# A change to a kernel

A Trainium2 kernel in Tile for eight cores. Each change is traced through the code before it is run; then its result is given, and at the end why.

## The reference

~~~python
import math
import jax, jax.numpy as jnp
from jax import lax
import numpy as np
D_MODEL = 2048
BATCH = 1
SEQ = 512
DEPTH = 1
CHUNK = 64
CONV_WIDTH = D_MODEL
CONV_K = 3
SSM_WIDTH = D_MODEL // 2
SSM_GROUP = 16
SSM_GROUPS = SSM_WIDTH // SSM_GROUP
SSM_STATE = 64
DT_MIN = 0.001
DT_MAX = 0.1
RMS_EPS = 1e-6
_SIZES = (CONV_WIDTH, CONV_WIDTH, CONV_WIDTH, CONV_WIDTH,
          SSM_WIDTH, SSM_WIDTH,
          D_MODEL, D_MODEL)
N_IN = int(sum(_SIZES))
SPLITS = tuple(int(s) for s in np.cumsum(_SIZES)[:-1])
kernel_name = "hybrid_conv_s5_gated_encoder"
def rmsnorm(x, g):
    x32 = x.astype(jnp.float32)
    y = x32 * lax.rsqrt(jnp.mean(x32 * x32, axis=-1, keepdims=True) + RMS_EPS)
    return (y * g.astype(jnp.float32)).astype(x.dtype)
def causal_depthwise_conv(v, w):
    L = v.shape[1]
    vp = jnp.pad(v, ((0, 0), (CONV_K - 1, 0), (0, 0)))
    out = w[0] * vp[:, 0:L]
    for k in range(1, CONV_K):
        out = out + w[k] * vp[:, k:k + L]
    return out
def s5_scan(u, a_re, a_im, log_dt, b_re, b_im, c_re, c_im, d_skip):
    bsz, L, _ = u.shape
    f32 = jnp.float32
    ug = u.astype(f32).reshape(bsz, L, SSM_GROUPS, SSM_GROUP)
    lam = lax.complex(a_re.astype(f32), a_im.astype(f32))
    dt = jnp.exp(log_dt.astype(f32))[:, None]
    lam_bar = jnp.exp(lam * dt)
    b = lax.complex(b_re.astype(f32), b_im.astype(f32))
    b_bar = ((lam_bar - 1.0) / lam)[..., None] * b
    bu = jnp.einsum('gpc,blgc->blgp', b_bar, ug.astype(jnp.complex64))
    a = jnp.broadcast_to(lam_bar, bu.shape)
    def combine(e1, e2):
        a1, h1 = e1
        a2, h2 = e2
        return a1 * a2, a2 * h1 + h2
    _, h = lax.associative_scan(combine, (a, bu), axis=1)
    c = lax.complex(c_re.astype(f32), c_im.astype(f32))
    y = jnp.einsum('gcp,blgp->blgc', c, h).real + d_skip.astype(f32) * ug
    return y.reshape(bsz, L, SSM_WIDTH)
def hybrid_layer(x, norm_g, w_in, conv_w, w_out_a, a_re, a_im, log_dt, b_re, b_im,
                 c_re, c_im, d_skip, w_glu, b_glu, w_out_b, w_o):
    h = rmsnorm(x, norm_g)
    proj = jnp.einsum('bld,dn->bln', h, w_in)
    v, bg, cg, za, u, zb, ga, gb = jnp.split(proj, SPLITS, axis=-1)
    ya = bg * causal_depthwise_conv(cg * v, conv_w)
    ya = jnp.einsum('blc,cd->bld', ya * jax.nn.silu(za), w_out_a)
    yb = jax.nn.gelu(s5_scan(u, a_re, a_im, log_dt, b_re, b_im, c_re, c_im, d_skip))
    yb = yb * jax.nn.sigmoid(jnp.einsum('blc,ce->ble', yb, w_glu.astype(jnp.float32))
                             + b_glu.astype(jnp.float32))
    yb = yb.astype(x.dtype)
    yb = jnp.einsum('blc,cd->bld', yb * jax.nn.silu(zb), w_out_b)
    m = jax.nn.sigmoid(ga) * ya + jax.nn.sigmoid(gb) * yb
    return x + jnp.einsum('bld,de->ble', m, w_o)
def setup_float32(seed: int = 0) -> dict:
    key = jax.random.key(0)
    ks = jax.random.split(key, 20)
    f32 = jnp.float32
    n = lambda k, shape, s: jax.random.normal(k, shape, f32) * s
    res_scale = 1.0 / math.sqrt(2.0 * DEPTH)
    G, P, c = SSM_GROUPS, SSM_STATE, SSM_GROUP
    a_im_base = math.pi * jnp.arange(P, dtype=f32)
    return {
        "x": n(ks[0], (BATCH, SEQ, D_MODEL), 1.0),
        "norm_g": 1.0 + n(ks[1], (DEPTH, D_MODEL), 0.02),
        "w_in": n(ks[2], (DEPTH, D_MODEL, N_IN), D_MODEL ** -0.5),
        "conv_w": n(ks[3], (DEPTH, CONV_K, CONV_WIDTH), CONV_K ** -0.5),
        "w_out_a": n(ks[4], (DEPTH, CONV_WIDTH, D_MODEL), CONV_WIDTH ** -0.5),
        "a_re": -0.5 + n(ks[5], (DEPTH, G, P), 0.01),
        "a_im": a_im_base + n(ks[6], (DEPTH, G, P), 0.01),
        "log_dt": jax.random.uniform(ks[7], (DEPTH, G), f32,
                                     math.log(DT_MIN), math.log(DT_MAX)),
        "b_re": n(ks[8], (DEPTH, G, P, c), (2.0 * c) ** -0.5),
        "b_im": n(ks[9], (DEPTH, G, P, c), (2.0 * c) ** -0.5),
        "c_re": n(ks[10], (DEPTH, G, c, P), (2.0 * P) ** -0.5),
        "c_im": n(ks[11], (DEPTH, G, c, P), (2.0 * P) ** -0.5),
        "d_skip": n(ks[12], (DEPTH, G, c), 1.0),
        "w_glu": n(ks[13], (DEPTH, SSM_WIDTH, SSM_WIDTH), SSM_WIDTH ** -0.5),
        "b_glu": n(ks[14], (DEPTH, SSM_WIDTH), 0.02),
        "w_out_b": n(ks[15], (DEPTH, SSM_WIDTH, D_MODEL), SSM_WIDTH ** -0.5),
        "w_o": n(ks[16], (DEPTH, D_MODEL, D_MODEL), D_MODEL ** -0.5 * res_scale),
        "final_g": 1.0 + n(ks[17], (D_MODEL,), 0.02),
    }
def reference_float32(x, norm_g, w_in, conv_w, w_out_a, a_re, a_im, log_dt, b_re, b_im,
              c_re, c_im, d_skip, w_glu, b_glu, w_out_b, w_o, final_g):
    for i in range(DEPTH):
        x = hybrid_layer(x, norm_g[i], w_in[i], conv_w[i], w_out_a[i], a_re[i], a_im[i],
                         log_dt[i], b_re[i], b_im[i], c_re[i], c_im[i], d_skip[i],
                         w_glu[i], b_glu[i], w_out_b[i], w_o[i])
    return rmsnorm(x, final_g)
_drawn_inputs = setup_float32
def setup_float32(seed=0):
    import zlib
    import numpy as np
    out = dict(_drawn_inputs(seed))
    spreads = {}
    factors = {'norm_g': 5.742,
     'a_re': 64.0,
     'a_im': 64.0,
     'log_dt': 64.0,
     'b_re': 64.0,
     'b_im': 64.0,
     'c_re': 64.0,
     'c_im': 64.0,
     'b_glu': 200.0,
     'final_g': 22.465,
     'd_skip': 4.719,
     'w_glu': 6.535,
     'w_out_b': 4.125}
    for name, (base, spread) in spreads.items():
        noise = np.random.default_rng([zlib.crc32(name.encode()), seed]).standard_normal(out[name].shape)
        drawn = base * np.exp(spread * noise) if base else spread * noise
        out[name] = __import__('jax').numpy.asarray(drawn.astype(out[name].dtype))
    for name, factor in factors.items():
        out[name] = (out[name] * factor).astype(out[name].dtype)
    return out
def setup_inputs():
    return {k: jnp.asarray(v).astype(jnp.bfloat16) for k, v in setup_float32(0).items()}
def reference(**inputs):
    out = reference_float32(**{k: v.astype(jnp.float32) for k, v in inputs.items()})
    return jax.tree.map(lambda v: v.astype(jnp.bfloat16), out)
~~~

## The kernel

This version passes the check below. Parts that the changes do not touch are left out, as marked.

~~~python
import math
import concourse.bass as bass
from concourse import mybir
from concourse.masks import make_identity
# ... lines 5 to 10 stand in the diff
ALL = ("core_a", "core_b", "hbm")
GROUPS = [list(range(8))]
MAGIC = 12582912.0
TWO_PI = 6.2831849
EPS = 1e-6
NL = 6
NP = (16 - NL) // 2
def input_shard_spec():
    return {
        "conv_w": (None, None, ALL),
        "w_out_a": (None, None, ALL),
        "a_re": (None, ALL, None),
        "a_im": (None, ALL, None),
        "log_dt": (None, ALL),
        "b_re": (None, ALL, None, None),
        "b_im": (None, ALL, None, None),
        "c_re": (None, ALL, None, None),
        "c_im": (None, ALL, None, None),
        "d_skip": (None, ALL, None),
# ... lines 30 to 35 stand in the diff
    V, S, P, T = nc.vector, nc.scalar, nc.gpsimd, nc.tensor
# ... lines 37 to 58 stand in the diff
            xv = x.rearrange("(j t) d -> j t d", t=4)
            w_in = ins["w_in"][0].rearrange("(k p) n -> p k n", p=128)
            rows = sb.tile([128, 128], BF, name="rows")
# ... lines 62 to 68 stand in the diff
            wu, wz = wuz[:].rearrange("p (a k) n -> p a (k n)", a=2)[:, 0].rearrange("p (k n) -> p k n", n=128), \
                wuz[:].rearrange("p (a k) n -> p a (k n)", a=2)[:, 1].rearrange("p (k n) -> p k n", n=128)
            V.memset(rows[:], 0.0)
            S.dma_start(out=xl[:, :, 0:256], in_=xv[:, :, 0:256])
            S.dma_start(out=rows[0:16, :], in_=ins["norm_g"][0].rearrange("(k p) -> k p", p=128))
            pid = nc.sync.partition_id()
            nc.sync.dma_start(out=xw, in_=x[bass.ds(pid * 64, 64), :].rearrange("(j t) d -> t j d", t=4))
            def load_x(c):
                return nc.sync.dma_start(out=xl[:, :, c * 256:(c + 1) * 256], in_=xv[:, :, c * 256:(c + 1) * 256])
            def load_a(c):
                ks = slice(c * 4, (c + 1) * 4)
                i1 = nc.sync.dma_start(out=wv[:, ks, :], in_=w_in[:, ks, bass.ds(pid * 256, 256)])
                nc.sync.dma_start(out=wcg[:, ks, :], in_=w_in[:, ks, bass.ds(pid * 256 + 4096, 256)])
                if c == 0:
                    load_x(1)
                    load_x(2)
                nc.sync.dma_start(out=wu[:, ks, :], in_=w_in[:, ks, bass.ds(pid * 128 + 8192, 128)])
                return i1
            load_a(0)
            load_a(1)
            wrm = sb.tile([128, 512], BF, name="yb")
            V.memset(wrm[:], 0.0)
            pw_ = mm.tile([128, 512], F32, name="mt")
            for _ in range(8):
                T.matmul(pw_[:], lhsT=wrm[:, 0:128], rhs=wrm[:], start=True, stop=True)
            idf = sb.tile([128, 128], F32, name="idf")
            make_identity(nc, idf[:])
            idb = sb.tile([128, 128], BF, name="idb")
            V.tensor_copy(out=idb[:], in_=idf[:])
            P.dma_start(out=ldt[32:36, :], in_=ins["log_dt"][0].rearrange("(a b) -> a b", b=2))
            P.dma_start(out=rows[16:20, :], in_=ins["a_re"][0].rearrange("(a b) p -> a (b p)", b=2))
            P.dma_start(out=rows[20:24, :], in_=ins["a_im"][0].rearrange("(a b) p -> a (b p)", b=2))
            P.dma_start(out=rows[24:30, :], in_=ins["conv_w"][0].rearrange("k (i p) -> (k i) p", p=128))
            P.dma_start(out=rows[30:31, :], in_=ins["b_glu"][:, :])
            P.dma_start(out=rows[31:32, :], in_=ins["d_skip"].rearrange("o g c -> o (g c)"))
            Bn = sb.tile([128, 2, 4, 16], BF, name="Bn")
            Cn = sb.tile([128, 2, 2, 64], BF, name="Cn")
            def load_seg(off):
                t = w8.tile([128, 16, 256], BF, name="wseg")
                nc.sync.dma_start(out=t[:], in_=w_in[:, :, bass.ds(pid * 256 + off, 256)])
                return t
            onesf = sb.tile([128, 128], F32, name="onesf")
            V.memset(onesf[:], 1.0)
            mh = sb.tile([128, 4], F32, name="mh")
            V.memset(mh[:], -0.5)
            epsc = sb.tile([128, 1], F32, name="epsc")
            V.memset(epsc[:], EPS)
            hpi = sb.tile([128, 1], F32, name="hpi")
            V.memset(hpi[:], TWO_PI / 4)
            sel = sb.tile([128, 128], F32, name="sel")
            for a in range(4):
                pr = slice(a * 32, (a + 1) * 32)
                V.tensor_copy(out=sel[pr, :].rearrange("p (b c) -> p b c", b=4),
                              in_=idf[pr, pr].unsqueeze(1).to_broadcast([32, 4, 32]))
            selb = sb.tile([128, 128], BF, name="selb")
            P.tensor_copy(out=selb[:], in_=sel[:])
# ... lines 125 to 128 left out
            png = aux.tile([128, 128], BF, name="ax")
            T.transpose(png[:, 0:16], rows[0:16, :], idb[0:16, 0:16])
            ng = sb.tile([128, 16], F32, name="ng")
            V.tensor_copy(out=ng[:], in_=png[:, 0:16])
            def xtr(k):
                pt = aux.tile([128, 512], BF, name="ax")
                for i in range(4):
                    T.transpose(pt[:, i * 128:(i + 1) * 128], xl[:, i, k * 128:(k + 1) * 128], idb[:])
                if k % 3 != 2:
                    V.tensor_scalar(out=xT[:, k, :], in0=pt[:], scalar1=ng[:, k:k + 1], scalar2=None, op0=ALU.mult)
                else:
                    S.activation(xT[:, k, :], pt[:], ACT.Copy, scale=ng[:, k:k + 1])
# ... lines 141 to 146 left out
            def s_ssq():
                for i in range(2):
                    jk = wk.tile([128, 2, 512], F32, name="jk")
                    S.activation(jk[0:64].rearrange("p a b -> p (a b)"), xw[:, i * 1024:(i + 1) * 1024], ACT.Square,
                                 accum_out=ssq[:, i:i + 1])
            def s_rstd():
                V.tensor_tensor(out=rst[:], in0=ssq[:, 0:1], in1=ssq[:, 1:2], op=ALU.add)
                V.tensor_scalar(out=rst[:], in0=rst[:], scalar1=1.0 / 2048.0, scalar2=EPS, op0=ALU.mult, op1=ALU.add)
                P.tensor_tensor(out=rst[:], in0=rst[:], in1=mh[0:64, 0:1], op=ALU.pow)
            dgs = sb.tile([128, 64], F32, name="dgs")
            P.memset(dgs[:], 0.0)
            def s_dg():
                V.tensor_scalar(out=dgs[0:64, :], in0=idf[0:64, 0:64], scalar1=rst[:], scalar2=None, op0=ALU.mult)
            def s_rbo():
                prb = aux.tile([128, 64], F32, name="ax")
                T.matmul(prb[:], lhsT=onesf[:], rhs=dgs[:], start=True, stop=True)
                V.tensor_copy(out=rbo[:], in_=prb[:])
                cc.remote_dma_broadcast_einops(rbG[:], rbo[:], remote_sem=cc.sems[10], repeat="R p f -> S p R f")
                cc.wait_inc(cc.sems[10], 16, acquire=[rbG[:]])
            xtr(0)
            s_ssq()
            pxo = aux.tile([128, 16 - NL, 64], BF, name="ax")
            for k in range(NL, 16):
                T.transpose(pxo[:, k - NL], xw[:, k * 128:(k + 1) * 128], idb[0:64, 0:64])
            xtr(1)
            xo_ = sb.tile([128, 2, NP, 64], BF, name="xo_")
            for i in range(2):
                V.tensor_tensor(out=xo_[:, i], in0=pxo[:, i * NP:(i + 1) * NP],
                                in1=ng[:, NL + i * NP:NL + (i + 1) * NP].unsqueeze(2).to_broadcast([128, NP, 64]), op=ALU.mult)
                cc.remote_dma_broadcast_einops(XG[i].rearrange("p r k n -> p r (k n)"), xo_[:, i].rearrange("p k n -> p (k n)"),
                                               remote_sem=cc.sems[8 + i], repeat="R p f -> S p R f")
            for i in range(2):
                cc.wait_inc(cc.sems[8 + i], 16, acquire=[XG[i]])
            s_rstd()
            s_dg()
            def behind_exchange():
                sent = cc.last_trigger
                first = load_a(2)
                tc.add_manual_dep(first.ins, sent.ins.name,
# ... lines 186 to 188 left out
                nc.sync.dma_start(out=wz[:], in_=w_in[:, :, bass.ds(pid * 128 + 9216, 128)])
                wza = load_seg(6144)
                wglu = sb.tile([128, 8, 128], BF, name="wglu")
                nc.sync.dma_start(out=wglu[:], in_=ins["w_glu"][0].rearrange("(s p) e -> p s e", p=128))
                for r, nm in enumerate(("re", "im")):
                    P.dma_start(out=Cn[:, r, 0, :], in_=ins["c_" + nm][0].rearrange("g c p -> (g c) p"))
                for r, nm in enumerate(("re", "im")):
                    P.dma_start(out=Bn[:, r], in_=ins["b_" + nm][0].rearrange("(a b) p c -> (b p) a c", b=2))
                return wbg, wza, wglu
            jot = sb.tile([128, 128], F32, name="jot")
            P.iota(jot[:], pattern=[[1, 128]], base=0, channel_multiplier=0,
                   allow_small_or_imprecise_dtypes=True)
            Btz = sb.tile([128, 2, 4, 4, 2, 16], BF, name="Btz")
            P.memset(Btz[:], 0.0)
            CLb = sb.tile([128, 2, 4, 5, 2, 16], BF, name="CLb")
            P.memset(CLb[:], 0.0)
            D = sb.tile([128, 4, 4, 32], BF, name="D")
            P.memset(D[:], 0.0)
            SR = sb.tile([128, 4, 129], BF, name="SR")
            SI = sb.tile([128, 4, 129], BF, name="SI")
            P.memset(SR[:, :, 0:1], 0.0)
            P.memset(SI[:, :, 0:1], 0.0)
# ... lines 211 to 231 left out
            def s_params():
                V.tensor_copy(out=rows[32:36, :].rearrange("a (b p) -> a b p", b=2),
                              in_=ldt[32:36, :].unsqueeze(2).to_broadcast([4, 2, 64]))
                ppr = aux.tile([128, 128], BF, name="ax")
                T.transpose(ppr[:], rows[:], idb[:])
# ... lines 237 to 239 left out
            def s_dskip():
                pd = aux.tile([128, 4], F32, name="ax")
                T.matmul(pd[:], lhsT=selb[:], rhs=gm[:], start=True, stop=True)
                V.tensor_tensor(out=dg32[:], in0=sel[:, 0:32].unsqueeze(1).to_broadcast([128, 4, 32]),
                                in1=pd[:].unsqueeze(2).to_broadcast([128, 4, 32]), op=ALU.mult)
            def s_den():
                V.tensor_tensor(out=den[:], in0=are, in1=are, op=ALU.mult)
                V.tensor_tensor(out=tmp4[:], in0=aim, in1=aim, op=ALU.mult)
                V.tensor_tensor(out=den[:], in0=den[:], in1=tmp4[:], op=ALU.add)
                V.reciprocal(out=den[:], in_=den[:])
            def turns(ph, n_):
                V.tensor_scalar(out=n_, in0=ph, scalar1=MAGIC, scalar2=None, op0=ALU.add)
# ... lines 252 to 254 left out
            def s_exp():
                S.activation(dt[:], ldc, ACT.Exp)
            def s_phase():
# ... lines 258 to 263 left out
                V.tensor_scalar(out=nn[:], in0=th[:], scalar1=1.0 / (2.0 * math.pi), scalar2=MAGIC, op0=ALU.mult, op1=ALU.add)
                V.tensor_scalar(out=nn[:], in0=nn[:], scalar1=MAGIC, scalar2=None, op0=ALU.subtract)
                V.scalar_tensor_tensor(out=f1[:], in0=nn[:], scalar=-C1, in1=th[:], op0=ALU.mult, op1=ALU.add)
                V.scalar_tensor_tensor(out=f1[:], in0=nn[:], scalar=-C2, in1=f1[:], op0=ALU.mult, op1=ALU.add)
                V.tensor_scalar(out=f1[:], in0=f1[:], scalar1=1.0 / (2.0 * math.pi), scalar2=None, op0=ALU.mult)
            a5 = sb.tile([128, 4, 5], F32, name="a5")
            def s_pow():
                S.activation(xt[:], xt[:], ACT.Exp)
# ... lines 272 to 274 left out
                V.tensor_scalar(out=nn[:], in0=f1[:], scalar1=4.0, scalar2=MAGIC, op0=ALU.mult, op1=ALU.add)
                V.tensor_scalar(out=nn[:], in0=nn[:], scalar1=MAGIC, scalar2=None, op0=ALU.subtract)
                V.scalar_tensor_tensor(out=f4[:], in0=f1[:], scalar=4.0, in1=nn[:], op0=ALU.mult, op1=ALU.subtract)
            def s_sin5():
                S.activation(sn5[:], ph5[:], ACT.Sin, scale=TWO_PI)
                S.activation(cs5[:], a5[:], ACT.Sin, scale=-TWO_PI, bias=hpi[:])
            phj = wk.tile([128, 4, 128], F32, name="f", bufs=7)
            aj = wk.tile([128, 4, 128], F32, name="f", bufs=7)
            def s_tab1():
                P.tensor_copy(out=D0[:], in_=xt[:, :, 4:5].to_broadcast([128, 4, 128]))
                P.memset(D0[:, :, 0:1], 0.0)
                V.tensor_tensor(out=phj[:], in0=f4[:].unsqueeze(2).to_broadcast([128, 4, 128]),
                                in1=jot[:].unsqueeze(1).to_broadcast([128, 4, 128]), op=ALU.mult)
                V.tensor_scalar(out=aj[:], in0=phj[:], scalar1=MAGIC, scalar2=None, op0=ALU.add)
# ... lines 289 to 292 left out
            def s_sinj():
                S.activation(sinj[:], phj[:], ACT.Sin, scale=TWO_PI)
                S.activation(cosj[:], aj[:], ACT.Sin, scale=-TWO_PI, bias=hpi[:])
                dmy = wk.tile([128, 1], F32, name="dmy")
                S.activation(dmy[:], hpi[:], ACT.Gelu_apprx_tanh)
            def s_ratio():
# ... lines 299 to 304 left out
                V.tensor_tensor(out=fre[:], in0=fre[:], in1=tmp4[:], op=ALU.add)
# ... lines 306 to 310 left out
            def cmul(eng, tag, shape, ar, ai, br, bi, outs_, conj=False):
# ... lines 312 to 318 left out
                if eng is P:
                    t_ = [wk.tile([128, 320], F32, name=f"cm{q}", bufs=1)[:, 0:n] for q in range(2)]
                else:
                    tj = wk.tile([128, 2, 512], F32, name="jk")
                    t_ = [tj[:, q, 0:n] for q in range(2)]
                for q in range(2):
                    tv.append(t_[q].rearrange(pat, **kw))
                eng.tensor_tensor(out=tv[0], in0=ar, in1=br, op=ALU.mult)
                eng.tensor_tensor(out=tv[1], in0=ai, in1=bi, op=ALU.mult)
                for ps, o_re, _ in outs_:
                    eng.tensor_tensor(out=o_re, in0=tv[0][ps], in1=tv[1][ps], op=ALU.add if conj else ALU.subtract)
                eng.tensor_tensor(out=tv[0], in0=ar, in1=bi, op=ALU.mult)
                eng.tensor_tensor(out=tv[1], in0=ai, in1=br, op=ALU.mult)
                for ps, _, o_im in outs_:
                    eng.tensor_tensor(out=o_im, in0=tv[0][ps], in1=tv[1][ps], op=ALU.subtract if conj else ALU.add)
            HALF = [slice(0, 64), slice(64, 128)]
            def s_bb():
                bc16 = lambda ap: ap.unsqueeze(2).to_broadcast([128, 4, 16])
                cmul(V, "a", [128, 4, 16], bc16(fre[:]), bc16(fim[:]), Bn[:, 0], Bn[:, 1],
                     [(slice(0, 128), Bb[:, 0], Bb[:, 1])])
# ... lines 339 to 343 left out
            def s_bt(r):
                pbt = aux.tile([128, 512], BF, name="ax")
                for gp in range(4):
                    T.transpose(pbt[:, gp * 128:(gp + 1) * 128],
                                Btz[:, r, gp].rearrange("p a b c -> p (a b c)"), idb[:])
                if r == 0:
                    S.copy(out=BT[:, r].rearrange("p a b -> p (a b)"), in_=pbt[:])
                else:
                    S.copy(out=BT[:, r].rearrange("p a b -> p (a b)"), in_=pbt[:])
            def s_cn():
                V.tensor_copy(out=Cn[:, :, 1, :], in_=Cn[:, :, 0, :])
            def s_ct():
                pct = aux.tile([128, 2, 128], BF, name="ax")
                for r in range(2):
                    T.transpose(pct[:, r], Cn[:, r].rearrange("p d c -> p (d c)"), idb[:])
# ... lines 359 to 363 left out
            def s_c():
                pw = lambda t: t[:].unsqueeze(3).to_broadcast([128, 4, 5, 16])
                cc_ = lambda r: Cz[:, r].unsqueeze(2).to_broadcast([128, 4, 5, 16])
                cmul(P, "c", [128, 4, 5, 16], pw(cs5), pw(sn5), cc_(0), cc_(1),
                     [(HALF[b], CLb[HALF[b], 0, :, :, b, :], CLb[HALF[b], 1, :, :, b, :]) for b in range(2)], conj=True)
            def s_taps():
                pk = aux.tile([128, 4, 4, 32], F32, name="ax")
                for gp in range(4):
                    for r in range(2):
                        for s_ in range(4):
                            T.matmul(pk[s_ * 32:(s_ + 1) * 32, gp].rearrange("p t c -> p (t c)"),
                                     lhsT=Btz[:, r, gp, 3].rearrange("p b c -> p (b c)"),
                                     rhs=CLb[:, r, gp, 0:4].rearrange("p t b c -> p (t b c)"),
                                     start=r == 0, stop=r == 1, tile_position=(0, s_ * 32))
                return pk
            def s_toep(pk):
                V.tensor_tensor(out=pk[:, :, 0, :], in0=pk[:, :, 0, :], in1=dg32[:], op=ALU.add)
                for s_ in range(4):
                    pr = slice(s_ * 32, (s_ + 1) * 32)
                    if s_ < 2:
                        S.copy(out=D[pr, :, s_:4, :], in_=pk[pr, :, 0:4 - s_, :])
                    else:
                        V.tensor_copy(out=D[pr, :, s_:4, :], in_=pk[pr, :, 0:4 - s_, :])
            def s_rb():
                gv = rbG[:].rearrange("p r (t j) -> p t r j", t=4)
                for t in range(4):
                    pr = slice(t * 32, (t + 1) * 32)
# ... lines 391 to 394 left out
                S.activation(rb2[:], rb[:], ACT.Square)
                S.activation(rbh[:], rb[:], ACT.Copy, scale=0.25)
            steps = {
                4: [s_params],
                5: [s_exp, s_den],
                6: [s_phase],
                7: [s_pow, s_cn],
                8: [s_sin5, s_tab1],
                9: [s_tab2, s_dskip, s_ct],
                10: [s_ratio, s_sinj],
                11: [s_c, s_bb],
                12: [s_b],
                13: [s_rb],
            }
            pu = mm.tile([128, 512], F32, name="mt")
            pv = [mm.tile([128, 512], F32, name="mt") for _ in range(2)]
            pcg = [mm.tile([128, 512], F32, name="mt") for _ in range(2)]
            def xk(k):
                if k < NL:
                    return xT[:, k, :].rearrange("p (t r j) -> p t r j", t=4, r=8)
                i, kk = divmod(k - NL, NP)
                return XG[i][:, :, kk, :].rearrange("p r (t j) -> p t r j", t=4)
            o4 = lambda ap: ap.rearrange("p (t r j) -> p t r j", t=4, r=8)
            def u_tiles(ks):
                for k in ks:
                    for gp in range(4):
                        for t in range(4):
                            T.matmul(pu[t * 32:(t + 1) * 32, gp * 128:(gp + 1) * 128].rearrange("p (r j) -> p r j", r=8), lhsT=wu[:, k, gp * 32:(gp + 1) * 32],
                                     rhs=xk(k)[:, t], start=k == 0 and gp == 0, stop=k == 15 and gp == 3,
                                     tile_position=(0, t * 32), skip_group_check=True)
            for k in range(16):
                if k == 3:
                    s_rbo()
                    wbg, wza, wglu = behind_exchange()
                st, sp = k == 0, k == 15
                for i in range(2):
                    T.matmul(o4(pv[i][:]), lhsT=wv[:, k, i * 128:(i + 1) * 128], rhs=xk(k), start=st, stop=sp)
                for i in range(2):
                    T.matmul(o4(pcg[i][:]), lhsT=wcg[:, k, i * 128:(i + 1) * 128], rhs=xk(k), start=st, stop=sp)
                if k + 2 < NL:
                    xtr(k + 2)
                if k == 7:
                    u_tiles(range(8))
                for f in steps.get(k, ()):
                    f()
            u_tiles(range(8, 16))
            pk = s_taps()
            wga = load_seg(10240)
            wgb = load_seg(12288)
            wob = sb.tile([128, 8, 256], BF, name="wob")
# ... lines 445 to 470 stand in the diff
                    for at, f in mid:
                        if at == k:
                            f()
                    T.matmul(o4(ps[:]), lhsT=w[:, k, i * 128:(i + 1) * 128] if wide else w[:, k, :],
                             rhs=xk(k), start=k == 0, stop=k == 15)
                return ps
            U = sb.tile([128, 4, 128], BF, name="U")
            V.tensor_tensor(out=U[:], in0=pu[:].rearrange("p (a b) -> p a b", a=4),
                            in1=rbU[:].unsqueeze(1).to_broadcast([128, 4, 128]), op=ALU.mult)
            t1 = [wk.tile([128, 512], F32, name="f", bufs=7) for _ in range(2)]
            cvp = [wk.tile([128, 6, 128], BF, name="cvp") for i in range(2)]
            def evac(ps, mul, out=None):
                f = wk.tile([128, 512], F32, name="f", bufs=7) if out is None else out
                S.copy(out=f[:], in_=ps[:])
                if mul is not None:
                    P.tensor_tensor(out=f[:], in0=f[:], in1=mul[:], op=ALU.mult)
                return f
            def t1_(i):
                evac(pv[i], rb2, t1[i])
            def cvp_(i):
                V.tensor_tensor(out=cvp[i][:, 2:6, :].rearrange("p a b -> p (a b)"), in0=pcg[i][:], in1=t1[i][:], op=ALU.mult)
            s_bt(0)
            s_bt(1)
            s_toep(pk)
            t1_(0)
            pE = [aux.tile([128, 512], F32, name="ax") for _ in range(2)]
            def e_in():
                for r in range(2):
                    for gp in range(4):
                        T.matmul(pE[r][:, gp * 128:(gp + 1) * 128], lhsT=BT[:, r, gp, :], rhs=U[:, gp, :], start=True, stop=True)
            t1_(1)
            pbg = [evac(proj(wbg, 0, mid=[(3, e_in)]), rbh)]
            pbg.append(evac(proj(wbg, 1), rbh))
            ca, sa, d0 = fl(cosj), fl(sinj), fl(D0)
            g12 = wk.tile([128, 2, 512], F32, name="jk")
            g1, g2 = g12[:, 0, :], g12[:, 1, :]
            g3_ = wk.tile([128, 512], F32, name="f", bufs=7)
            g3 = g3_[:]
            h12 = wk.tile([128, 2, 512], F32, name="jk")
            h1, h2 = h12[:, 0, :], h12[:, 1, :]
            V.tensor_tensor(out=g1, in0=pE[0][:], in1=ca, op=ALU.mult)
            V.tensor_tensor(out=g3, in0=pE[1][:], in1=sa, op=ALU.mult)
            V.tensor_tensor(out=g1, in0=g1, in1=g3, op=ALU.add)
            V.tensor_tensor_scan(h1, d0, g1, 0.0, op0=ALU.mult, op1=ALU.add)
            V.tensor_tensor(out=g2, in0=pE[1][:], in1=ca, op=ALU.mult)
            V.tensor_tensor(out=g3, in0=pE[0][:], in1=sa, op=ALU.mult)
            V.tensor_tensor(out=g2, in0=g2, in1=g3, op=ALU.subtract)
            V.tensor_tensor_scan(h2, d0, g2, 0.0, op0=ALU.mult, op1=ALU.add)
            v3 = lambda t: t.rearrange("p (a b) -> p a b", a=4)
            V.tensor_tensor(out=g1, in0=h1, in1=ca, op=ALU.mult)
            V.tensor_tensor(out=g2, in0=h2, in1=sa, op=ALU.mult)
            V.tensor_tensor(out=SR[:, :, 1:129], in0=v3(g1), in1=v3(g2), op=ALU.subtract)
            V.tensor_tensor(out=g1, in0=h2, in1=ca, op=ALU.mult)
            V.tensor_tensor(out=g2, in0=h1, in1=sa, op=ALU.mult)
            V.tensor_tensor(out=SI[:, :, 1:129], in0=v3(g1), in1=v3(g2), op=ALU.add)
            pza = [evac(proj(wza, 0), rb)]
            pY = aux.tile([128, 512], F32, name="ax")
            def y_out():
                gr = [slice(gp * 32, (gp + 1) * 32) for gp in range(4)]
                for t in range(4):
                    for gp in range(4):
                        T.matmul(pY[gr[gp], t * 128:(t + 1) * 128], lhsT=D[:, gp, t, :], rhs=U[:, gp, :],
                                 start=t == 0, stop=False, tile_position=(0, gp * 32), skip_group_check=True)
                for r, st_ in enumerate((SR, SI)):
                    for t in range(4):
                        for gp in range(4):
                            T.matmul(pY[gr[gp], t * 128:(t + 1) * 128],
                                     lhsT=CLb[:, r, gp, t + 1].rearrange("p b c -> p (b c)"),
                                     rhs=st_[:, gp, 0:128], start=False, stop=r == 1 and t == 3,
                                     tile_position=(0, gp * 32), skip_group_check=True)
                S.activation(yb[:], pY[:], ACT.Gelu_apprx_tanh)
            yb = wrm
# ... lines 543 to 549 stand in the diff
                else:
                    S.activation(out, in_, ACT.Tanh, scale=0.5, bias=bias)
            cvp_(0)
            cvp_(1)
            cb = pbg
            for i in range(2):
                V.memset(cvp[i][:, 0:2, 0:1], 0.0)
                V.tensor_copy(out=cvp[i][:, 0:2, 1:128], in_=cvp[i][:, 4:6, 0:127])
                tap = lambda b: cvp[i][:, b:b + 4, :].rearrange("p a b -> p (a b)")
                co = wk.tile([128, 512], BF, name="co")
                V.tensor_scalar(out=co[:], in0=tap(0), scalar1=cwc(0, i), scalar2=None, op0=ALU.mult)
                V.scalar_tensor_tensor(out=co[:], in0=tap(1), scalar=cwc(1, i), in1=co[:], op0=ALU.mult, op1=ALU.add)
                V.scalar_tensor_tensor(out=co[:], in0=tap(2), scalar=cwc(2, i), in1=co[:], op0=ALU.mult, op1=ALU.add)
                V.tensor_tensor(out=cb[i][:], in0=pbg[i][:], in1=co[:], op=ALU.mult)
            zt = sb.tile([128, 512], BF, name="zt")
            tanh_half(zt[:], zs[:])
# ... lines 566 to 582 stand in the diff
            def gate(w, i, nm, mid=()):
                ps = proj(w, i, mid=mid)
                gs = wk.tile([128, 512], F32, name="f", bufs=7)
                V.tensor_tensor(out=gs[:], in0=ps[:], in1=rb[:], op=ALU.mult)
                t_ = sb.tile([128, 512], BF, name=f"s{nm}{i}")
                tanh_half(t_[:], gs[:])
                sg[nm, i] = t_
            pza.append(evac(proj(wza, 1), rb))
            ya_tile(0)
            pgl = aux.tile([128, 512], F32, name="ax")
            def glu():
                for s in range(8):
                    T.matmul(pgl[:], lhsT=wglu[:, s, :], rhs=ybAll[:, s, :], start=s == 0, stop=s == 7)
                gt = sb.tile([128, 512], BF, name="gt")
# ... lines 597 to 701 stand in the diff
~~~

## The check

Each version is built for the chip and then run in the instruction-level simulator with its race detector on. The run must end, and the outputs must be finite and agree with the reference within bounds. A version can fail by a data race, a semaphore race, a deadlock, NaN or inf, wrong values, a read of memory that it has not written, or a refusal by the build. The simulator fills memory that was never written with NaN and refuses most reads of bytes that still belong to an earlier tile. Tile gives a tile its slot at its first write; tiles of one tag take their slots in the order in which the code first writes them, while other ready work may be reordered; a deadlock over slots is found when the kernel is built.

## Change 1, to the kernel above

~~~diff
--- before.py
+++ after.py
@@ -5,6 +5,7 @@
 from concourse.replica_groups import CoreAddress, get_dma_mask_from_physical, logical_to_physical_core_id
 BF = mybir.dt.bfloat16
 F32 = mybir.dt.float32
+U32 = mybir.dt.uint32
 ALU = mybir.AluOpType
 ACT = mybir.ActivationFunctionType
 PSUM = bass.MemoryType.PSUM
@@ -30,6 +31,8 @@
         "w_glu": (None, None, ALL),
         "b_glu": (None, ALL),
         "w_out_b": (None, None, ALL),
+        "w_o": (None, None, ALL),
+        "final_g": (ALL,),
     }
 def kernel(tc, ins, outs):
     nc = tc.nc
@@ -37,22 +40,28 @@
     with (
         tc.tile_pool(name="sb", bufs=1) as sb,
         tc.tile_pool(name="wk", bufs=2) as wk,
-        tc.tile_pool(name="w8", bufs=7) as w8,
+        tc.tile_pool(name="w8", bufs=5) as w8,
         tc.tile_pool(name="mm", bufs=5, space=PSUM) as mm,
         tc.tile_pool(name="aux", bufs=3, space=PSUM) as aux,
     ):
         ybAll = sb.tile([128, 8, 512], BF, name="ybAll")
         yb2All = sb.tile([128, 8, 512], BF, name="yb2All")
         yaAll = sb.tile([128, 2, 8, 512], BF, name="yaAll")
-        MA = [sb.tile([128, 8, 64], BF, name=f"MA{h}") for h in range(2)]
-        G = [ybAll, yb2All]
+        MAx = sb.tile([128, 2, 8, 256], BF, name="MAx")
+        MA = [ybAll[:].rearrange("p r n -> p (r n)")[:, t * 2048:(t + 1) * 2048].rearrange("p (r n) -> p r n", r=8) for t in range(2)]
+        MA += [MAx[:, t] for t in range(2)]
+        xT = sb.tile([128, NL, 512], BF, name="xT")
+        Gx = sb.tile([128, 8, 258], BF, name="Gx")
         XGt = sb.tile([128, 2, 8, NP, 64], BF, name="XGt")
         XG = [XGt[:, i] for i in range(2)]
         rbG = sb.tile([128, 8, 64], F32, name="rbG")
-        shared = [XGt[:], rbG[:], ybAll[:], yb2All[:], yaAll[:], MA[0][:], MA[1][:]]
+        xg_ = XGt[:].rearrange("p a r k n -> p (a r k n)")
+        g_ = lambda ap: ap.rearrange("p (r n) -> p r n", r=8)
+        G = [g_(xg_[:, 0:2064]), g_(xg_[:, 2064:4128]), g_(xT[:].rearrange("p k n -> p (k n)")[:, 0:2064]), Gx[:]]
+        shared = [XGt[:], rbG[:], ybAll[:], yb2All[:], yaAll[:], MAx[:], xT[:], Gx[:]]
         E = mybir.EngineType
         with (
-            tc.collective(replica_groups=GROUPS, shared_outs=shared, sems=11) as cc,
+            tc.collective(replica_groups=GROUPS, shared_outs=shared, sems=17) as cc,
             tc.manual_schedule(engines={E.PE, E.Activation, E.DVE, E.Pool, E.SP}),
         ):
             x = ins["x"][0]
@@ -62,7 +71,6 @@
             ldt = sb.tile([36, 2], BF, name="ldt")
             xl = w8.tile([128, 4, 1024], BF, name="wseg")
             xw = w8.tile([128, 2, 2048], BF, name="wseg")[0:64, 0, :]
-            xT = sb.tile([128, NL, 512], BF, name="xT")
             wv = w8.tile([128, 16, 256], BF, name="wseg")
             wcg = w8.tile([128, 16, 256], BF, name="wseg")
             wuz = w8.tile([128, 16, 256], BF, name="wseg")
@@ -445,26 +453,10 @@
             nc.sync.dma_start(out=wob[:], in_=ins["w_out_b"][0].rearrange("(s p) e -> p s e", p=128))
             woa = sb.tile([128, 16, 256], BF, name="woa")
             nc.sync.dma_start(out=woa[:], in_=ins["w_out_a"][0].rearrange("(s p) e -> p s e", p=128))
-            xo = sb.tile([128, 2, 512], BF, name="xo")
-            xown = x[bass.ds(pid * 64, 64), :].rearrange("(h q) d -> q h d", h=2)
-            for ec in range(4):
-                nc.sync.dma_start(out=xo[ec * 32:(ec + 1) * 32], in_=xown[:, :, ec * 512:(ec + 1) * 512])
-            fg = sb.tile([128, 512], BF, name="fg")
-            for ec in range(4):
-                nc.sync.dma_start(out=fg[ec * 32:(ec + 1) * 32, :],
-                                  in_=ins["final_g"][ec * 512:(ec + 1) * 512].partition_broadcast(32))
-            wo = []
-            wov = ins["w_o"][0].rearrange("(k p) e -> p k e", p=128)
-            wo7 = XGt[:].rearrange("p a r k n -> p (a r k n)")[:, 0:4096].rearrange("p (a n) -> p a n", a=2)
-            def load_wo(q, eng=nc.sync):
-                if q < 7:
-                    t = w8.tile([128, 2, 2048], BF, name="wseg")[:]
-                else:
-                    t = wo7
-                eng.dma_start(out=t, in_=wov[:, 2 * q:2 * q + 2, :])
-                wo.append(t)
-            for q in range(2):
-                load_wo(q)
+            xo = sb.tile([128, 4, 256], BF, name="xo")
+            nc.sync.dma_start(out=xo[:], in_=xv[:, :, bass.ds(pid * 256, 256)])
+            fg = sb.tile([128, 256], BF, name="fg")
+            nc.sync.dma_start(out=fg[:], in_=ins["final_g"][:].partition_broadcast(128))
             def proj(w, i, wide=True, mid=()):
                 ps = mm.tile([128, 512], F32, name="mt")
                 for k in range(16):
@@ -543,7 +535,6 @@
             zs = evac(proj(wz, 0, wide=False, mid=[(9, y_out)]), rb)
             cc.remote_dma_broadcast_einops(ybAll[:], yb[:], remote_sem=cc.sems[0], repeat="R p f -> S p R f")
             cc.wait_inc(cc.sems[0], 16, acquire=[ybAll[:]])
-            load_wo(2, P)
             def tanh_half(out, in_, bias=None):
                 if bias is None:
                     S.activation(out, in_, ACT.Tanh, scale=0.5)
@@ -566,17 +557,13 @@
             zq = sb.tile([128, 512], BF, name="zq")
             V.tensor_scalar(out=zs[:], in0=zs[:], scalar1=0.125, scalar2=None, op0=ALU.mult)
             V.scalar_tensor_tensor(out=zq[:], in0=zt[:], scalar=1.0, in1=zs[:], op0=ALU.add, op1=ALU.mult)
-            perm_in = lambda ap: ap.rearrange("p (ts h j) -> p h ts j", h=2, j=8)
-            perm_out = lambda ap: ap.rearrange("p (h ts j) -> p h ts j", h=2, j=8)
             def ya_tile(i):
                 za = pza[i]
                 zt_ = wk.tile([128, 512], BF, name="zt_")
                 tanh_half(zt_[:], za[:])
                 V.tensor_tensor(out=za[:], in0=za[:], in1=cb[i][:], op=ALU.mult)
                 ya = wk.tile([128, 512], BF, name="ya")
-                for h in range(2):
-                    V.scalar_tensor_tensor(out=perm_out(ya[:])[:, h], in0=perm_in(zt_[:])[:, h], scalar=1.0,
-                                           in1=perm_in(za[:])[:, h], op0=ALU.add, op1=ALU.mult)
+                V.scalar_tensor_tensor(out=ya[:], in0=zt_[:], scalar=1.0, in1=za[:], op0=ALU.add, op1=ALU.mult)
                 cc.remote_dma_broadcast_einops(yaAll[:, i], ya[:], remote_sem=cc.sems[2 + i], repeat="R p f -> S p R f")
                 cc.wait_inc(cc.sems[2 + i], 16, acquire=[yaAll[:, i]])
             sg = {}
@@ -597,105 +584,90 @@
                 tanh_half(gt[:], pgl[:], bias=bgl[:])
                 gq = sb.tile([128, 512], BF, name="gq")
                 V.tensor_tensor(out=gq[:], in0=yb[:], in1=zq[:], op=ALU.mult)
-                for h in range(2):
-                    V.scalar_tensor_tensor(out=perm_out(yb2[:])[:, h], in0=perm_in(gt[:])[:, h], scalar=1.0,
-                                           in1=perm_in(gq[:])[:, h], op0=ALU.add, op1=ALU.mult)
+                V.scalar_tensor_tensor(out=yb2[:], in0=gt[:], scalar=1.0, in1=gq[:], op0=ALU.add, op1=ALU.mult)
                 cc.remote_dma_broadcast_einops(yb2All[:], yb2[:], remote_sem=cc.sems[1], repeat="R p f -> S p R f")
                 cc.wait_inc(cc.sems[1], 16, acquire=[yb2All[:]])
                 ya_tile(1)
             yb2 = sb.tile([128, 512], BF, name="yb2")
             gate(wga, 0, "ga", mid=[(10, glu)])
-            load_wo(3, P)
-            load_wo(4, P)
             gate(wga, 1, "ga")
-            load_wo(5)
+            wo = w8.tile([128, 16, 256], BF, name="wseg")
+            nc.sync.dma_start(out=wo[:], in_=ins["w_o"][0].rearrange("(k p) e -> p k e", p=128))
             gate(wgb, 0, "gb")
             gate(wgb, 1, "gb")
             dmy2 = wk.tile([128, 1], F32, name="dmy")
             S.activation(dmy2[:], epsc[:], ACT.Sqrt)
-            for q in range(6, 8):
-                load_wo(q)
-            for h in range(2):
-                hs = slice(h * 256, (h + 1) * 256)
-                m = wk.tile([128, 8, 2, 8, 4], BF, name="m")
+            def mix(t):
+                ts = slice(t * 128, (t + 1) * 128)
+                m = wk.tile([128, 2, 128], BF, name="m")
                 for i in range(2):
                     es = slice(i * 128, (i + 1) * 128)
                     pyb = mm.tile([128, 512], F32, name="mt")
                     for s in range(8):
-                        T.matmul(pyb[:, 0:256], lhsT=wob[:, s, es], rhs=yb2All[:, s, hs], start=s == 0, stop=s == 7)
+                        T.matmul(pyb[:, 0:128], lhsT=wob[:, s, es], rhs=yb2All[:, s, ts], start=s == 0, stop=s == 7)
                     pya = mm.tile([128, 512], F32, name="mt")
                     for ii in range(2):
                         for s in range(8):
-                            T.matmul(pya[:, 0:256], lhsT=woa[:, s * 2 + ii, es], rhs=yaAll[:, ii, s, hs],
+                            T.matmul(pya[:, 0:128], lhsT=woa[:, s * 2 + ii, es], rhs=yaAll[:, ii, s, ts],
                                      start=ii == 0 and s == 0, stop=ii == 1 and s == 7)
-                    v_ = lambda ap: ap.rearrange("p (ts j) -> p ts j", j=8)
-                    mb = wk.tile([128, 256], F32, name="mb")
-                    ma = wk.tile([128, 256], F32, name="ma")
-                    V.scalar_tensor_tensor(out=v_(mb[:]), in0=perm_in(sg["gb", i][:])[:, h], scalar=1.0,
-                                           in1=v_(pyb[:, 0:256]), op0=ALU.add, op1=ALU.mult)
-                    V.scalar_tensor_tensor(out=v_(ma[:]), in0=perm_in(sg["ga", i][:])[:, h], scalar=1.0,
-                                           in1=v_(pya[:, 0:256]), op0=ALU.add, op1=ALU.mult)
-                    q4 = lambda ap: ap.rearrange("p (t s j) -> p t s j", t=4, s=8)
-                    V.tensor_tensor(out=m[:, :, i].rearrange("p s j t -> p t s j"), in0=q4(ma[:]), in1=q4(mb[:]), op=ALU.add)
-                cc.remote_dma_broadcast_einops(MA[h][:], m[:].rearrange("p s i j t -> p s (i j t)"),
-                                               remote_sem=cc.sems[4 + h], rearrange="R p S f -> S p R f")
-                cc.wait_inc(cc.sems[4 + h], 16, acquire=[MA[h][:]])
-            ov = outs[0][0].rearrange("(r h q) (ec e) -> h ec q r e", r=8, h=2, ec=4)
-            def w_o(h, mid=None):
+                    mb = wk.tile([128, 128], F32, name="mb")
+                    ma = wk.tile([128, 128], F32, name="ma")
+                    V.scalar_tensor_tensor(out=mb[:], in0=sg["gb", i][:, ts], scalar=1.0, in1=pyb[:, 0:128],
+                                           op0=ALU.add, op1=ALU.mult)
+                    V.scalar_tensor_tensor(out=ma[:], in0=sg["ga", i][:, ts], scalar=1.0, in1=pya[:, 0:128],
+                                           op0=ALU.add, op1=ALU.mult)
+                    V.tensor_tensor(out=m[:, i], in0=ma[:], in1=mb[:], op=ALU.add)
+                cc.remote_dma_broadcast_einops(MA[t], m[:].rearrange("p i n -> p (i n)"), remote_sem=cc.sems[4 + t],
+                                               repeat="R p f -> S p R f")
+                cc.wait_inc(cc.sems[4 + t], 16, acquire=[MA[t]])
+            for t in range(4):
+                mix(t)
+            ov = outs[0][0].rearrange("(c t) d -> t c d", t=4)
+            ot_ = [w8.tile([128, 2, 2048], BF, name="wseg") for _ in range(2)]
+            GSEM = [11, 12, 13, 14]
+            def w_o(t):
                 po = mm.tile([128, 512], F32, name="mt")
-                if h:
-                    for ec in range(4):
-                        T.matmul(po[ec * 32:(ec + 1) * 32, :], lhsT=idb[:, ec * 32:(ec + 1) * 32], rhs=xo[:, h, :],
-                                 start=True, stop=False)
+                T.matmul(po[:, 0:256], lhsT=idb[:], rhs=xo[:, t, :], start=True, stop=False)
                 for k in range(16):
-                    if mid is not None and k == mid[0]:
-                        mid[1]()
-                    for ec in range(4):
-                        T.matmul(po[ec * 32:(ec + 1) * 32, :], lhsT=MA[h][:, k // 2, (k % 2) * 32:(k % 2) * 32 + 32],
-                                 rhs=wo[k // 2][:, k % 2, ec * 512:(ec + 1) * 512], start=h == 0 and k == 0, stop=k == 15)
+                    T.matmul(po[:, 0:256], lhsT=MA[t][:, k // 2, (k % 2) * 128:(k % 2 + 1) * 128], rhs=wo[:, k, :],
+                             start=False, stop=k == 15)
                 return po
-            class Rows:
-                def __init__(self, h, po):
-                    self.h = h
-                    self.sq = wk.tile([128, 1], F32, name="sq")
-                    self.rg = wk.tile([128, 512], F32, name="f", bufs=7)
-                    jk3 = wk.tile([128, 512], BF, name="jk3")
-                    if h == 0:
-                        V.tensor_tensor(out=self.rg[:], in0=po[:], in1=xo[:, h, :], op=ALU.add)
-                        S.activation(jk3[:], self.rg[:], ACT.Square, accum_out=self.sq[:])
+            def send(t, po):
+                mine = G[t][:, 0, :]
+                jk3 = wk.tile([128, 256], BF, name="jk3")
+                S.activation(jk3[:], po[:, 0:256], ACT.Square, accum_out=mine[:, 256:258].bitcast(F32))
+                V.tensor_tensor(out=mine[:, 0:256], in0=po[:, 0:256], in1=fg[:], op=ALU.mult)
+            def gather(t):
+                sm = wk.tile([128, 1], F32, name="sm")
+                for arm in tc.SwitchCoreId([E.Pool, E.SP, E.DVE, E.Activation]):
+                    rank = arm.logical % 8
+                    at = lambda r: logical_to_physical_core_id(arm.logical - rank + r, arm.node_id_4)
+                    masks = [get_dma_mask_from_physical(at(r), at(0)) for r in range(8)]
+                    if rank:
+                        to = CoreAddress.from_physical(at(0))
+                        cc.remote_dma(G[t][:, rank, :].bitcast(U32), G[t][:, 0, :].bitcast(U32), remote_sem=cc.sems[GSEM[t]], pid=to.pnc, routing_id=to.rid,
+                                      dma_engine_mask=masks[rank])
                     else:
-                        S.activation(jk3[:], po[:], ACT.Square, accum_out=self.sq[:])
-                        V.tensor_tensor(out=self.rg[:], in0=po[:], in1=fg[:], op=ALU.mult)
-                def store(self):
-                    h = self.h
-                    pq = aux.tile([128, 1], F32, name="ax")
-                    for ec in range(4):
-                        T.matmul(pq[ec * 32:(ec + 1) * 32, :], lhsT=sel[:, ec * 32:(ec + 1) * 32], rhs=self.sq[:],
-                                 start=True, stop=True, tile_position=(0, ec * 32))
-                    rs = wk.tile([128, 1], F32, name="rs")
-                    S.activation(rs[:], pq[:], ACT.Sqrt, scale=1.0 / 2048.0, bias=epsc[:])
-                    V.reciprocal(out=rs[:], in_=rs[:])
-                    fo = wk.tile([128, 512], BF, name="ya")
-                    if h == 0:
-                        V.scalar_tensor_tensor(out=fo[:], in0=self.rg[:], scalar=rs[:], in1=fg[:], op0=ALU.mult, op1=ALU.mult)
-                    else:
-                        V.tensor_scalar(out=fo[:, 0:336], in0=self.rg[:, 0:336], scalar1=rs[:], scalar2=None, op0=ALU.mult)
-                        S.activation(fo[:, 336:512], self.rg[:, 336:512], ACT.Copy, scale=rs[:])
-                    for arm in tc.SwitchCoreId([E.Pool, E.SP] + [E.Activation] * h):
-                        rank = arm.logical % 8
-                        at = lambda r: logical_to_physical_core_id(arm.logical - rank + r, arm.node_id_4)
-                        masks = [get_dma_mask_from_physical(at(r), at(0)) for r in range(8)]
-                        if rank:
-                            to = CoreAddress.from_physical(at(0))
-                            cc.remote_dma(G[h][:, rank, :], fo[:], remote_sem=cc.sems[6 + h], pid=to.pnc, routing_id=to.rid,
-                                          dma_engine_mask=masks[rank])
-                        else:
-                            for ec in range(4):
-                                (S if h else nc.sync).dma_start(out=ov[h, ec][:, 0, :], in_=fo[ec * 32:(ec + 1) * 32, :])
-                            cc.wait_inc(cc.sems[6 + h], sum(bin(m).count("1") for m in masks[1:]), acquire=[G[h][:]])
-                            for ec in range(4):
-                                nc.sync.dma_start(out=ov[h, ec][:, 1:8, :], in_=G[h][ec * 32:(ec + 1) * 32, 1:8, :])
-            po0 = w_o(0)
-            r0 = Rows(0, po0)
-            po1 = w_o(1, mid=(8, r0.store))
-            Rows(1, po1).store()
+                        cc.wait_inc(cc.sems[GSEM[t]], sum(bin(m).count("1") for m in masks[1:]), acquire=[G[t]])
+                        V.tensor_reduce(out=sm[:], in_=G[t][:, :, 256:258].bitcast(F32).rearrange("p r o -> p (r o)"),
+                                        axis=mybir.AxisListType.X, op=ALU.add)
+                        S.activation(sm[:], sm[:], ACT.Sqrt, scale=1.0 / 2048.0, bias=epsc[:])
+                        V.reciprocal(out=sm[:], in_=sm[:])
+                        o = ot_[t // 2][:, t % 2]
+                        o3 = o.rearrange("p (r n) -> p r n", r=8)
+                        V.tensor_scalar(out=o3[:, 0:4], in0=G[t][:, 0:4, 0:256], scalar1=sm[:], scalar2=None, op0=ALU.mult)
+                        S.activation(o3[:, 4:6], G[t][:, 4:6, 0:256], ACT.Copy, scale=sm[:])
+                        P.tensor_scalar(out=o3[:, 6:8], in0=G[t][:, 6:8, 0:256], scalar1=sm[:], scalar2=None, op0=ALU.mult)
+                        nc.sync.dma_start(out=ov[t], in_=o)
+            po = w_o(0)
+            send(0, po)
+            po = w_o(1)
+            send(1, po)
+            gather(0)
+            po = w_o(2)
+            send(2, po)
+            gather(1)
+            po = w_o(3)
+            send(3, po)
+            gather(2)
+            gather(3)
~~~

### Trace

1. Hunks in order.
 - `U32` is added, and `w_o` and `final_g` join the shard spec on their last axis.
 - `w8` goes from 7 to 5 slots. `MA` becomes four [128,8,256] views: two on `ybAll`, two on the new `MAx`. `G` becomes four [128,8,258] views on `XGt` (two), `xT` and the new `Gx`. `xT` moves earlier, and `sems` goes 11 to 17.
 - `xo`, `fg` become column slices, and the split `load_wo` loads go.
 - The `perm_in`/`perm_out` reordering of `ya` and `yb2` goes.
 - The two-half mix/`w_o`/`Rows` tail becomes four quarters: `mix`, `w_o`, `send`, `gather`. Semaphores are 4..7 for `MA` and 11..14 for `G`.

2. Do five slots of `wseg` suffice? First writes run `xl, xw, wv, wcg, wuz, wbg, wza, wga, wgb, wo, ot_[0], ot_[1]`; the `wbg` line is left out, but `behind_exchange` returns it. The first five fill the slots. `wbg` and `wza` are now loaded on SP at k=3 and need the slots of `xl` and `xw`. `xw` is last read by the `pxo` transposes and `s_ssq`, both before the loop. `xl` is last read by `xtr(5)`, emitted after the k=3 matmuls, later in the code than the `wza` load. Is that a cycle? `xtr(5)` needs PE, an aux bank and columns 640:768 of `xl`, loaded by `load_x(2)` in `load_a(0)`. The k=3 matmuls need `wv`/`wcg` chunk 0, also from `load_a(0)`. The SP loads queued behind `wza` (`wglu` and later) feed neither. SP stalls, PE goes on, and the slot comes free.

3. Later slots. `wga` takes a slot when `wv` or `wcg` ends at k=15; `wgb` the other. `wo` is loaded after `gate(wga, 1)`, when `wbg` (read by `proj(wbg, 1)`) and `wuz` (read for `zs`) are finished. `ot_` needs two more, available from `wuz` and `wza`, whose last read is `proj(wza, 1)`. Each tile is 8192 bytes in either shape. No cycle.

4. Space: minus 16384 for two slots, plus 8192 - 2048 for `MAx` against the old `MA`, plus 4128 for `Gx`; the other tiles stay or shrink. The sum falls.

5. Token order without the permutation. `xv` has token 4j+t, so a column is t*128+c with c = token//4; `xw` rows t*16+j with rank r give c = 16r+j, which agrees with `(t r j)`. `mix(t)` slices t*128..t*128+127 from `yb2All`, `yaAll` and `sg`, all now in that order. For t=0 these are tokens 0,4,..,508; for t=3 tokens 3,7,..,511.

6. Contraction. `MA[t][:, k // 2, (k % 2) * 128:...]` is rank k//2, half k%2, feature 256(k//2)+128(k%2)+p = 128k+p. `wo[:, k, :]` holds row 128k+p of the core's 256 columns. For k=0, 7, 15 these are rows 0.., 896.., 1920... The identity matmul opens the group with `start=True` and adds `xo[:, t, :]`, token 4c+t, columns pid*256... One group per bank, output 256 fp32 in one bank. The result is x + m·w_o for the owned columns.

7. Normalisation. `send` squares `po` (residual included) into a sum over 256 columns and stores `po*fg` in bf16. Rank 0 adds eight sums, then sqrt(sum/2048+eps) and reciprocal. `o3` puts rank r in columns 256r.., and `ov[t]` maps partition c to token 4c+t. The three slices 0:4, 4:6, 6:8 cover all ranks. One bf16 rounding before the scale is small.

8. Does `MA[0]`/`MA[1]` on `ybAll` race with a slower core's `glu`? A peer sends only after `mix` reads `yb2All`, guarded by `cc.wait_inc(cc.sems[1], 16, ...)`, which counts every core. A core's `yb2` comes from `gt`, from `pgl`, after the eight matmuls that read `ybAll`. So every core has read `ybAll` before any `MA` write can start.

9. Does `G[0]`, `G[1]` on `XGt` and `G[2]` on `xT` race with `xk` reads at rank 0? The last reads are in `gate(wgb, 1)`. A peer's `remote_dma` into `G[t]` follows its `w_o(t)`, which needs `MA[t]` from rank 0. Rank 0's `m` reads `sg["gb", 1]`, derived from that projection's PSUM result, and the Trainium skill's page "TensorE: Matmul & The Clock Gate" says matmuls complete in program order, so earlier reads are over too. The local write to `G[t][:, 0, :]` follows the same `po`. Sizes: 4128 of 5120 elements in `XGt`, 2064 of 3072 in `xT`.

10. Operand alignment. A `G` row is 516 bytes, G[1] starts at byte 4128, and the sum sits at byte 512 of the row: all multiples of 4, so the fp32 bitcasts are aligned as the "SBUF — State Buffer" page of the Trainium skill demands. U32 shapes are [128,129] on both sides. The view `"p r o -> p (r o)"` merges a stride of 129 with a dimension of size 1; the printed lines do not show whether the builder wants contiguity there. It names a legal single-step pattern, but stays a small build risk.

11. Who writes `G` before the reduce? Column 0 is written locally by ScalarE and VectorE; columns 1..7 by peers, awaited with the sum of the mask bits on `cc.sems[GSEM[t]]`. Each t has its own semaphore, and 4..7, 8..10 and 11..14 do not overlap and stay below 17. Nothing can satisfy another's wait. `Gx` and `MAx` are read only after their waits.

12. PSUM in `send`: ScalarE and VectorE both read `po`'s bank. The "PSUM — Partial Sum Buffer" page of the Trainium skill counts read against read as a collision, but both access the same tile, for which Tile serialises two engines on one bank. `scalar_tensor_tensor` in `mix` has one PSUM input. Pool touches only SBUF.

13. The arms. The listed engines Pool, SP, DVE and Activation cover every instruction in the rank-0 arm. Can rank 0 block peers? Its DVE waits in `gather(0)` after all four `mix` calls and after `send(1)`; peers need only `MA` from rank 0 for every `w_o(t)`, already sent by then. A peer's `gather(t)` waits on nothing from rank 0's `gather(t)`. Hence no cross-core cycle. `sm` and `o` are first written inside an arm; `sm` has two slots, and `sm` of gather 2 follows the reads of gather 0 in the same queues.

14. Removed parts: the `load_wo` calls had no waits of their own, and `wo7` on `XGt` goes with its reader. The old `sems[6 + h]` waits go with their sends; 6 and 7 now serve `MA`.

15. Weighing: the riskiest new access is the peers' writes into `G[0]` over `XGt`, closed by `cc.wait_inc(cc.sems[4 + t], 16, acquire=[MA[t]])`, since rank 0's share of `MA` follows its last `xk` read. What remains is builder behaviour: the size-1 merge and tiles first written inside an arm. A pass is forecast, with a build refusal as the likeliest miss.

Verdict before the run: it passes the check (chance of passing: 77 in 100).

### Result

The version passed the check.

## Why change 1 passed

A near version produced NaN or inf:

~~~text
concourse.bass_interp.WorkerFailure: Worker process crashed during simulation: 3 (exit code 1), 5 (exit code 1)
Worker 3 raised bass_rust.NonfiniteError: XGt_115 has 1 nan elements, 0.0030281007751937986%
(The other workers' errors are in this exception's `raised`, and on stderr.)
~~~

From that version to this one:

~~~diff
--- before.py
+++ after.py
@@ -6,4 +6,5 @@
 BF = mybir.dt.bfloat16
 F32 = mybir.dt.float32
+U32 = mybir.dt.uint32
 ALU = mybir.AluOpType
 ACT = mybir.ActivationFunctionType
@@ -645,5 +646,5 @@
                     if rank:
                         to = CoreAddress.from_physical(at(0))
-                        cc.remote_dma(G[t][:, rank, :], G[t][:, 0, :], remote_sem=cc.sems[GSEM[t]], pid=to.pnc, routing_id=to.rid,
+                        cc.remote_dma(G[t][:, rank, :].bitcast(U32), G[t][:, 0, :].bitcast(U32), remote_sem=cc.sems[GSEM[t]], pid=to.pnc, routing_id=to.rid,
                                       dma_engine_mask=masks[rank])
                     else:
~~~

It holds because the packed row keeps its meaning. `send` puts an fp32 sum of squares into two bf16 elements of the row: `accum_out=mine[:, 256:258].bitcast(F32)`. The low half of that fp32 number is arbitrary bits. Seen as bf16, it is a NaN whenever its eight exponent bits are all ones and its mantissa is not zero.

The near version sent the row as bf16 through `cc.remote_dma(G[t][:, rank, :], G[t][:, 0, :], ...)`. The message names `XGt_115` with 1 nan element, 0.0030281 %, which is 1 in 33024 = 128 × 258: exactly one row block of `G[0]` or `G[1]`, which lie on `XGt`. Worker 3 raised it; worker 5 crashed too, but its error is not printed. Both were likely senders reading their own block. Which element was NaN is not printed, but the repaired run moves the same bytes and its outputs are finite. A NaN in the 256 data columns, or in the high half of a sum, would have failed the repaired run too, so it was the low half of a sum.

With `.bitcast(U32)` on both operands the block is [128, 129] of an integer dtype, where no pattern is a NaN, and the same bytes move. The reader at rank 0 takes the sum with `.bitcast(F32)`. The deciding rule, that the simulator tests a DMA operand for non-finite values in the dtype of the view through which it is read, rests on the message and on the repair passing with only the view's dtype changed. On a chip the bf16 copy has equal dtypes, so no cast; harm there is unlikely, not run.

The trace in hindsight. The pass rests on steps 8, 9 and 11, whose ordering arguments hold. Step 10 came nearest to the real risk: it noted that "U32 shapes are [128,129] on both sides" but tested alignment, never what the fp32 halves would be as bf16.

Step 13 is false in "follows the reads of gather 0 in the same queues": `sm` is first written by VectorE in `tensor_reduce`, while ScalarE (`S.activation(o3[:, 4:6], ...)`) and Pool (`P.tensor_scalar`) also read it. Those reads are on other queues, so Tile's slot tracking must order the reuse.

Step 11 is false in "`Gx` and `MAx` are read only after their waits": each of the seven senders reads its own `G[3][:, 0, :]`, on `Gx`, as the source of `cc.remote_dma`, and no `cc.wait_inc` runs in its arm. That read is ordered by the local writes in `send(3, po)`, so no race follows.

The pass settles the size-1 merge of step 10 and the tiles first written in an arm (13, 15) for the builder. Step 2 leaned on the left-out `wbg` load.

To carry over. When a change packs fp32 words into a bf16 tile and sends the tile, check the dtype under which each transfer views those bytes: the simulator here refused a bf16 view that held a NaN pattern, and an integer view of the same bytes passed.
